# Position encoding built on chip from compact row and column tables, with normalised tokens kept apart from the raw ones and the spill of x moved later in the modulation stage

A Trainium2 kernel in raw Bass, reviewed for correctness before it was run.

## The reference

~~~python
import jax, jax.numpy as jnp
from jax import lax
import numpy as np
D_MODEL = 2048
BATCH = 1
SEQ = 128
DEPTH = 1
DEC_BATCH = 1
DEC_SEQ = 512
PAST_LEN = 128
GRID_W = 64
N_MOD = 6
EPS = 1e-6
DN_HEADS = 8
DN_DK = 128
DN_DV = 128
DN_CHUNK = 64
CONV_K = 3
QK_W = DN_HEADS * DN_DK
V_W = DN_HEADS * DN_DV
GM_GROUPS = 8
GM_CH = 128
GM_WIDTH = GM_GROUPS * GM_CH
GM_CHUNK = 128
N_IN = 2 * QK_W + 2 * V_W + 4 * DN_HEADS + 2 * GM_WIDTH + 2 * D_MODEL
PEER_HEADS = 8
PEER_NKEYS = 128
PEER_EXPERTS = PEER_NKEYS * PEER_NKEYS
PEER_DKEY = 256
PEER_TOPK = 16
PEER_TOKEN_BLOCK = 128
kernel_name = "hybrid_deltanet_gmlp_peer_diffusion_step"
def rmsnorm(x, w):
    xf = x.astype(jnp.float32)
    y = xf * lax.rsqrt(jnp.mean(xf * xf, axis=-1, keepdims=True) + EPS)
    return (y * w.astype(jnp.float32)).astype(x.dtype)
def l2norm(x):
    xf = x.astype(jnp.float32)
    return (xf * lax.rsqrt(jnp.sum(xf * xf, axis=-1, keepdims=True) + EPS)).astype(x.dtype)
def split_last(a, sizes):
    return jnp.split(a, np.cumsum(sizes)[:-1].tolist(), axis=-1)
def grid_pos_embed(T, dtype):
    rows = T // GRID_W
    r, col = jnp.meshgrid(jnp.arange(rows, dtype=jnp.float32), jnp.arange(GRID_W, dtype=jnp.float32), indexing='ij')
    quarter = D_MODEL // 4
    freq = 1.0 / (10000.0 ** (jnp.arange(quarter, dtype=jnp.float32) / quarter))
    def enc(p):
        ang = p.reshape(-1, 1) * freq
        return jnp.concatenate([jnp.sin(ang), jnp.cos(ang)], axis=-1)
    return jnp.concatenate([enc(r), enc(col)], axis=-1).astype(dtype)
def adaln(cond, w_mod, b_mod):
    m = jax.nn.silu(cond) @ w_mod + b_mod
    return m.reshape(cond.shape[0], N_MOD, D_MODEL)
def short_conv(x, w):
    C = x.shape[-1]
    return lax.conv_general_dilated(x, w[:, None, :].astype(x.dtype), window_strides=(1,),
                                    padding=[(CONV_K // 2, CONV_K // 2)],
                                    dimension_numbers=('NWC', 'WIO', 'NWC'), feature_group_count=C)
def gated_delta_chunked(q, k, v, g, beta, s0):
    B, T, H, _ = q.shape
    n = T // DN_CHUNK
    f32 = jnp.float32
    def to_chunks(a):
        a = a.astype(f32).reshape((B, n, DN_CHUNK, H) + a.shape[3:])
        return jnp.moveaxis(a, (1, 3), (0, 2))
    qc = to_chunks(q) * (DN_DK ** -0.5)
    kc = to_chunks(k)
    vc = to_chunks(v)
    bc = to_chunks(beta)
    gc = jnp.cumsum(to_chunks(g), axis=-1)
    idx = jnp.arange(DN_CHUNK)
    causal = idx[:, None] >= idx[None, :]
    strict = idx[:, None] > idx[None, :]
    decay = jnp.exp(jnp.where(causal, gc[..., :, None] - gc[..., None, :], -jnp.inf))
    kb = kc * bc[..., None]
    m = jnp.where(strict, jnp.einsum('nbhid,nbhjd->nbhij', kb, kc) * decay, 0.0)
    tri = m + jnp.eye(DN_CHUNK, dtype=f32)
    rhs = jnp.concatenate([vc * bc[..., None], kb * jnp.exp(gc)[..., None]], axis=-1)
    sol = lax.linalg.triangular_solve(tri, rhs, left_side=True, lower=True, unit_diagonal=True)
    u_c, w_c = sol[..., :DN_DV], sol[..., DN_DV:]
    qk = jnp.einsum('nbhid,nbhjd->nbhij', qc, kc) * decay
    def step(S, xs):
        qi, ki, ui, wi, gi, qki = xs
        v_new = ui - jnp.einsum('bhcd,bhde->bhce', wi, S)
        o = (jnp.einsum('bhcd,bhde->bhce', qi * jnp.exp(gi)[..., None], S)
             + jnp.einsum('bhij,bhje->bhie', qki, v_new))
        glast = gi[..., -1]
        S = (S * jnp.exp(glast)[..., None, None]
             + jnp.einsum('bhcd,bhce->bhde', ki * jnp.exp(glast[..., None] - gi)[..., None], v_new))
        return S, o
    S, o = lax.scan(step, s0.astype(f32), (qc, kc, u_c, w_c, gc, qk))
    o = jnp.moveaxis(o, (0, 2), (1, 3)).reshape(B, T, H, DN_DV)
    return o.astype(v.dtype), S.astype(v.dtype)
def chunk_spatial_gate(u, vg, norm_w, w_s, b_s):
    B, T, _ = u.shape
    n = T // GM_CHUNK
    u = jax.nn.gelu(u)
    vg = rmsnorm(jax.nn.gelu(vg), norm_w).reshape(B, n, GM_CHUNK, GM_GROUPS, GM_CH)
    mixed = jnp.einsum('gts,bnsgc->bntgc', w_s, vg) + b_s.T[None, None, :, :, None]
    return u * mixed.reshape(B, T, GM_WIDTH)
def peer(h, w_query, sub_keys, expert_u, expert_v):
    B, T, D = h.shape
    q = jnp.einsum('btd,dhk->bthk', h, w_query).reshape(B, T, PEER_HEADS, 2, PEER_DKEY // 2)
    s = jnp.einsum('bthpk,hpnk->bthpn', q, sub_keys)
    sv, si = lax.top_k(s, PEER_TOPK)
    cand = (sv[..., 0, :, None] + sv[..., 1, None, :]).reshape(B, T, PEER_HEADS, PEER_TOPK * PEER_TOPK)
    cidx = (si[..., 0, :, None] * PEER_NKEYS + si[..., 1, None, :]).reshape(B, T, PEER_HEADS, PEER_TOPK * PEER_TOPK)
    best, pos = lax.top_k(cand, PEER_TOPK)
    eidx = jnp.take_along_axis(cidx, pos, axis=-1)
    gates = jax.nn.softmax(best.astype(jnp.float32), axis=-1).astype(h.dtype)
    nb = (B * T) // PEER_TOKEN_BLOCK
    hb = h.reshape(nb, PEER_TOKEN_BLOCK, D)
    ib = eidx.reshape(nb, PEER_TOKEN_BLOCK, PEER_HEADS * PEER_TOPK)
    gb = gates.reshape(nb, PEER_TOKEN_BLOCK, PEER_HEADS * PEER_TOPK)
    def block(args):
        hx, ix, gx = args
        act = jax.nn.gelu(jnp.einsum('nd,ned->ne', hx, expert_u[ix]))
        return jnp.einsum('ne,ned->nd', act * gx, expert_v[ix])
    return lax.map(block, (hb, ib, gb)).reshape(B, T, D)
def trunk_layer(x, mod, s0, lp):
    B, T, _ = x.shape
    sh1, sc1, gt1, sh2, sc2, gt2 = [mod[:, i, None, :] for i in range(N_MOD)]
    h = rmsnorm(x, lp['norm_mix']) * (1 + sc1) + sh1
    proj = h @ lp['w_in']
    qkv, z, bf, bb, af, ab, u, vg, ga, gb = split_last(
        proj, [2 * QK_W + V_W, V_W, DN_HEADS, DN_HEADS, DN_HEADS, DN_HEADS, GM_WIDTH, GM_WIDTH, D_MODEL, D_MODEL])
    qkv = jax.nn.silu(short_conv(qkv, lp['conv_w']))
    q, k, v = split_last(qkv, [QK_W, QK_W, V_W])
    q = l2norm(q.reshape(B, T, DN_HEADS, DN_DK))
    k = l2norm(k.reshape(B, T, DN_HEADS, DN_DK))
    v = v.reshape(B, T, DN_HEADS, DN_DV)
    beta = jax.nn.sigmoid(jnp.stack([bf, bb], 0).astype(jnp.float32))
    a = jnp.stack([af, ab], 0).astype(jnp.float32)
    g = (-jnp.exp(lp['dn_a_log'].astype(jnp.float32))[:, None, None, :]
         * jax.nn.softplus(a + lp['dn_dt_bias'].astype(jnp.float32)[:, None, None, :]))
    o_f, s_f = gated_delta_chunked(q, k, v, g[0], beta[0], s0[:, 0])
    flip = lambda t: jnp.flip(t, axis=1)
    o_b, s_b = gated_delta_chunked(flip(q), flip(k), flip(v), flip(g[1]), flip(beta[1]), s0[:, 1])
    o = o_f + flip(o_b)
    o = rmsnorm(o, lp['dn_norm']) * jax.nn.silu(z.reshape(B, T, DN_HEADS, DN_DV))
    p_a = o.reshape(B, T, V_W) @ lp['w_branch_a']
    p_b = chunk_spatial_gate(u, vg, lp['gm_norm'], lp['gm_w_s'], lp['gm_b_s']) @ lp['w_branch_b']
    merged = jax.nn.sigmoid(ga) * p_a + jax.nn.sigmoid(gb) * p_b
    x = x + gt1 * (merged @ lp['w_out'])
    h2 = rmsnorm(x, lp['norm_ffn']) * (1 + sc2) + sh2
    x = x + gt2 * peer(h2, lp['peer_w_query'], lp['peer_sub_keys'], lp['peer_u'], lp['peer_v'])
    return x, jnp.stack([s_f, s_b], axis=1)
def setup_inputs(seed: int = 0) -> dict:
    key = jax.random.key(seed)
    ks = jax.random.split(key, 32)
    f32 = jnp.float32
    L, D = DEPTH, D_MODEL
    nrm = lambda k, shape, scale: jax.random.normal(k, shape, f32) * scale
    dt = jnp.exp(jax.random.uniform(ks[11], (L, 2, DN_HEADS), f32, np.log(1e-3), np.log(1e-1)))
    return {
        'x_prompt': nrm(ks[0], (BATCH, SEQ, D), 1.0),
        'x_sample': nrm(ks[1], (DEC_BATCH, DEC_SEQ, D), 1.0),
        'state_delta': nrm(ks[2], (DEC_BATCH, DEPTH, 2, DN_HEADS, DN_DK, DN_DV), DN_DK ** -0.5),
        'c': nrm(ks[3], (DEC_BATCH, D), 1.0),
        'c_ctx': nrm(ks[4], (D,), 1.0),
        'w_mod': nrm(ks[5], (L, D, N_MOD * D), D ** -0.5),
        'b_mod': nrm(ks[6], (L, N_MOD * D), 0.02),
        'norm_mix': 1.0 + nrm(ks[7], (L, D), 0.02),
        'w_in': nrm(ks[8], (L, D, N_IN), D ** -0.5),
        'conv_w': nrm(ks[9], (L, CONV_K, 2 * QK_W + V_W), CONV_K ** -0.5),
        'dn_a_log': jnp.log(jax.random.uniform(ks[10], (L, 2, DN_HEADS), f32, 1.0, 16.0)),
        'dn_dt_bias': dt + jnp.log(-jnp.expm1(-dt)),
        'dn_norm': 1.0 + nrm(ks[12], (L, DN_DV), 0.02),
        'gm_norm': 1.0 + nrm(ks[13], (L, GM_WIDTH), 0.02),
        'gm_w_s': nrm(ks[14], (L, GM_GROUPS, GM_CHUNK, GM_CHUNK), GM_CHUNK ** -0.5),
        'gm_b_s': 1.0 + nrm(ks[15], (L, GM_GROUPS, GM_CHUNK), 0.02),
        'w_branch_a': nrm(ks[16], (L, V_W, D), V_W ** -0.5),
        'w_branch_b': nrm(ks[17], (L, GM_WIDTH, D), GM_WIDTH ** -0.5),
        'w_out': nrm(ks[18], (L, D, D), D ** -0.5),
        'norm_ffn': 1.0 + nrm(ks[19], (L, D), 0.02),
        'peer_w_query': nrm(ks[20], (L, D, PEER_HEADS, PEER_DKEY), D ** -0.5),
        'peer_sub_keys': nrm(ks[21], (L, PEER_HEADS, 2, PEER_NKEYS, PEER_DKEY // 2), (PEER_DKEY // 2) ** -0.5),
        'peer_u': nrm(ks[22], (L, PEER_EXPERTS, D), D ** -0.5),
        'peer_v': nrm(ks[23], (L, PEER_EXPERTS, D), PEER_HEADS ** -0.5),
        'norm_final': 1.0 + nrm(ks[24], (D,), 0.02),
    }
def reference(x_prompt, x_sample, state_delta, c, c_ctx, w_mod, b_mod, norm_mix, w_in, conv_w,
              dn_a_log, dn_dt_bias, dn_norm, gm_norm, gm_w_s, gm_b_s, w_branch_a, w_branch_b, w_out,
              norm_ffn, peer_w_query, peer_sub_keys, peer_u, peer_v, norm_final):
    xp = x_prompt
    xs = x_sample + grid_pos_embed(x_sample.shape[1], x_sample.dtype)[None]
    ctx_s0 = jnp.zeros((x_prompt.shape[0], 2, DN_HEADS, DN_DK, DN_DV), x_prompt.dtype)
    new_states = []
    for l in range(DEPTH):
        lp = {
            'norm_mix': norm_mix[l], 'w_in': w_in[l], 'conv_w': conv_w[l], 'dn_a_log': dn_a_log[l],
            'dn_dt_bias': dn_dt_bias[l], 'dn_norm': dn_norm[l], 'gm_norm': gm_norm[l], 'gm_w_s': gm_w_s[l],
            'gm_b_s': gm_b_s[l], 'w_branch_a': w_branch_a[l], 'w_branch_b': w_branch_b[l], 'w_out': w_out[l],
            'norm_ffn': norm_ffn[l], 'peer_w_query': peer_w_query[l], 'peer_sub_keys': peer_sub_keys[l],
            'peer_u': peer_u[l], 'peer_v': peer_v[l],
        }
        mod_ctx = adaln(c_ctx[None, :], w_mod[l], b_mod[l])
        mod_lat = adaln(c, w_mod[l], b_mod[l])
        xp, st = trunk_layer(xp, mod_ctx, ctx_s0, lp)
        new_states.append(st)
        xs, _ = trunk_layer(xs, mod_lat, state_delta[:, l], lp)
    y_prompt = rmsnorm(xp, norm_final)
    y_sample = rmsnorm(xs, norm_final)
    new_state_delta = jnp.stack(new_states, axis=1)
    return (y_prompt, y_sample, new_state_delta)
_drawn_inputs = setup_inputs
def setup_inputs(seed=0):
    import zlib
    import numpy as np
    out = dict(_drawn_inputs(seed))
    spreads = {}
    factors = {'dn_norm': 22.505,
     'gm_norm': 20.016,
     'gm_b_s': 22.832,
     'norm_ffn': 10.89,
     'norm_final': 8.146}
    for name, (base, spread) in spreads.items():
        noise = np.random.default_rng([zlib.crc32(name.encode()), seed]).standard_normal(out[name].shape)
        drawn = base * np.exp(spread * noise) if base else spread * noise
        out[name] = __import__('jax').numpy.asarray(drawn.astype(out[name].dtype))
    for name, factor in factors.items():
        out[name] = (out[name] * factor).astype(out[name].dtype)
    return out
~~~

## The kernel before

This version passed the check below.

Parts that the change does not touch are left out, as marked.

~~~python
import math
from contextlib import ExitStack
import numpy as np
import concourse.bass as bass
from concourse import mybir
from concourse.alu_op_type import AluOpType as ALU
ACT = mybir.ActivationFunctionType
AX_X = mybir.AxisListType.X
F32 = mybir.dt.float32
I32 = mybir.dt.int32
U32 = mybir.dt.uint32
P = 128
D = 2048
KD = D // P
NB = 5
NT = NB * P
LAT = NT - P
H = 8
HD = H * P
NMOD = 6
TOPK = 16
NKEYS = 128
EPS = 1e-6
COL = 512
TILE = 2048
LEVELS = 7
BIG = 1e30
LOWEST = -3.0e38
FULL = 4
FEW = 4
PAIRS = FULL * 16 + (16 - FULL) * FEW
SH1, SC1, GT1, SH2, SC2, GT2 = range(NMOD)
M_FIRST = 2 * D // COL
M_REST = 4 * D // COL
PICKS = P
DENSE = 224
SPARE = 2 * P - DENSE
PARTS = P // SPARE
HALF = 64
TOKENS = 8
GROUPS = DENSE // TOKENS
ROWS = 3 * 2 * PICKS + 2 * PICKS // PARTS
# ... lines 43 to 62 left out
RING, E, HL, C, DD, BG, ARENA = 0, 8192, 12288, 20480, 32768, 41216, 50176
def allocate(nc, ctx):
    def sb(name, shape, dtype=F32):
        return ctx.enter_context(nc.sbuf_tensor(f"{name}_sb", [P, *shape], dtype))
# ... lines 67 to 85 left out
    t.ps = ctx.enter_context(nc.psum_tensor("ps", [P, 8, COL], F32))
    t.mod_rows = nc.dram_tensor("mod_rows", (2, 4 * D), F32).ap()
    t.h_rows = nc.dram_tensor("h_rows", (P, 3 * D), F32).ap()
    t.x_rows = nc.dram_tensor("x_rows", (NB, P, D), F32).ap()
# ... lines 90 to 93 left out
    def sem(name):
        t.own.append(nc.alloc_semaphore(name, t.cleared.pop(0) if t.cleared else None))
# ... lines 96 to 194 left out
def mod_tile(pe, t, m):
    n, kq = m // 4, m % 4
    pe.wait_ge(t.mod_full[m % 3], 16 * (m // 3 + 1))
    if kq == 0:
        after(pe, t.mod_copied, n)
    modulate(pe, t.ps[:, 6, :], t, 4 * kq, t.mod_slot[m % 3], kq == 0, kq == 3).then_inc(t.mod_used, 1)
def mod_sum(pe, t, n):
    pe.wait_ge(t.mod_copied, n + 1)
    after(pe, t.mod_row, n)
    pe.matmul(t.ps[0:2, 7, :], t.sel[:, 0:2], t.mod_part, start=True, stop=True).then_inc(t.mod_summed, 1)
def mod_copy(act, nc, t, n):
    act.wait_ge(t.mod_used, 4 * n + 4)
# ... lines 207 to 216 left out
def mod_store(pool, t, n):
    pool.wait_ge(t.mod_row, n + 1)
    pool.dma_start(t.mod_rows[:, n * COL:(n + 1) * COL], t.mod_line).then_inc(t.mod_out[n % 2], 16)
def mod_feed(pool, t, a, m, store=True):
    if m + 3 < 4 * M_REST:
        mod_load(pool, t, a, m + 3)
# ... lines 223 to 270 left out
def weigh(dve, nc, t, e):
    seg, _, _ = of_row(t, e)
    n = seg.number + 1
    dve.wait_ge(t.gelu_done, n)
    nc.vector.tensor_tensor(seg.weight, seg.weight, seg.dots, ALU.mult).then_inc(t.weight_done, 1)
    dve.wait_ge(t.weight_done, n)
def use_row(dve, nc, t, e, rows):
    seg, p, adds = of_row(t, e)
    total = seg.total
    if not adds:
        nc.vector.tensor_tensor_reduce(rows, rows, total, 1.0, 0.0, ALU.mult, ALU.add,
                                       seg.dots[:, p:p + 1]).then_inc(t.rows_used, 1)
        return
    dve.wait_ge(t.rows_used, e)
    if p:
        nc.vector.scalar_tensor_tensor(out=total, in0=rows, scalar=seg.weight[:, p:p + 1], in1=total,
                                       op0=ALU.mult, op1=ALU.add).then_inc(t.rows_used, 1)
    else:
        nc.vector.tensor_scalar(total, rows, seg.weight[:, p:p + 1], None, ALU.mult).then_inc(t.rows_used, 1)
def use_rows(dve, nc, t, rows):
    for e in rows:
        slot, full, landed = t.place[e]
        dve.wait_ge(full, landed)
        if turns(t, e):
            weigh(dve, nc, t, e)
        use_row(dve, nc, t, e, slot)
def gelu_rows(act, nc, t, rows):
    for e in rows:
        if turns(t, e):
            seg, _, _ = of_row(t, e)
            act.wait_ge(t.rows_used, e)
            nc.scalar.activation(seg.dots, seg.dots, ACT.Gelu_apprx_tanh).then_inc(t.gelu_done, 1)
def modulation(nc, t, a):
    groups = M_FIRST
    tiles = 4 * groups
    x = [t.m[:, DD:DD + D]] + [t.m[:, C + i * D:C + (i + 1) * D] for i in range(NB - 1)]
    pos = [t.m[:, BG + i * D:BG + (i + 1) * D] for i in range(NB - 1)]
    part = [t.m[:, E + i * COL:E + (i + 1) * COL] for i in range(2)]
    bias = t.m[:, E + 1024:E + 1024 + 2 * KD]
    cond_in, pos_in, small_done, sel_step = (t.sem("mo_" + n) for n in ("cond_in", "pos_in", "small_done", "sel_step"))
    copied, turned = (t.sem("mo_" + n) for n in ("copied", "turned"))
    x_done, sumsq, rstd, xn_done, biased = (t.sem("mo_" + n) for n in ("x_done", "sumsq", "rstd", "xn_done", "biased"))
    ss, root, inv = t.stat[:, 48:53], t.stat[:, 53:58], t.stat[:, 58:63]
    with nc.Block() as block:
        @block.sync
        def _(sp):
            sp.dma_start(t.cond[:], a["cond"]).then_inc(cond_in, 16)
            sp.dma_start(t.ident[:], a["c_ident"]).then_inc(cond_in, 16)
            for n in range(tiles):
                load_tile(sp, t, a["w_mod"], n, n)
            for n in range(4):
                load_tile(sp, t, a["w_qkv"], tiles + n, n)
        @block.scalar
        def _(act):
            for b in range(NB):
                act.dma_start(x[b], a["x"][b]).then_inc(t.x_in, 16)
            for b in range(1, NB):
                act.dma_start(pos[b - 1], a["c_pos"][b - 1]).then_inc(pos_in, 16)
            act.dma_start(t.tri[:], a["c_tri"]).then_inc(t.x_in, 16)
            act.dma_start(t.small[:, 1:33], a["c_small"]).then_inc(t.x_in, 16)
            act.dma_start(t.small[:, 33:34], a["dn_norm"]).then_inc(t.x_in, 16)
            act.dma_start(t.cw[:], a["conv_w"]).then_inc(t.x_in, 16)
            act.dma_start(t.gate_const[:, 0:16], a["a_log"].partition_broadcast(P)).then_inc(t.x_in, 16)
            act.dma_start(t.gate_const[:, 16:32], a["dt_bias"].partition_broadcast(P)).then_inc(t.x_in, 16)
            act.dma_start(t.stat[:, 32:48], a["norm_mix"]).then_inc(t.x_in, 16)
            act.dma_start(bias, a["b_mod_t"]).then_inc(t.x_in, 16)
            act.wait_ge(cond_in, 32)
            act.wait_ge(small_done, 1)
            nc.scalar.activation(t.scond[:, :, 0:2], t.cond[:], ACT.Silu).then_inc(small_done, 1)
            def copy(n):
                tile_done(act, t, 4 * n + 3)
                after(act, turned, n - 1)
                nc.scalar.activation(part[n % 2], t.ps[:, n % 2, :], ACT.Copy).then_inc(copied, 1)
            act.wait_ge(t.x_in, 16 * 13)
            nc.scalar.activation(t.gate_const[:, 0:16], t.gate_const[:, 0:16], ACT.Exp).then_inc(t.init, 1)
            for b in range(NB):
                if b:
                    act.wait_ge(x_done, b)
                    act.dma_start(t.x_rows[b], x[b]).then_inc(t.x_spilled, 16)
                copy(b)
                nc.scalar.activation(t.ps[:, 4:8, :].rearrange("p a n -> p (a n)"), x[b],
                                     ACT.Square, accum_out=ss[:, b:b + 1]).then_inc(sumsq, 1)
                act.wait_ge(sumsq, b + 1)
            act.wait_ge(rstd, 1)
            nc.scalar.activation(root, root, ACT.Sqrt).then_inc(rstd, 1)
            for n in range(NB, groups):
                copy(n)
        @block.tensor
        def _(pe):
            def turn(n):
                pe.wait_ge(copied, n + 1)
                for j in range(4):
                    o = 2 * (4 * n + j)
                    mm = pe.matmul(t.ps[:, 2, o:o + 2], part[n % 2][:, j * P:(j + 1) * P], t.sel[:, 0:2],
                                   start=True, stop=True)
                mm.then_inc(turned, 1)
            pe.wait_ge(small_done, 2)
            pe.wait_ge(sel_step, 3)
            for n in range(groups):
                after(pe, copied, n - 1)
                for kq in range(4):
                    tile_full(pe, t, 4 * n + kq)
                    mm = modulate(pe, t.ps[:, n % 2, :], t, 4 * kq, tile_slot(t, 4 * n + kq), kq == 0, kq == 3)
                    mm.then_inc(t.tile_done, 1)
                if n:
                    turn(n - 1)
            turn(groups - 1)
        @block.vector
        def _(dve):
            nc.vector.memset(t.scond[:], 0.0).then_inc(small_done, 1)
            nc.vector.memset(t.ones[:], 1.0).then_inc(t.init, 1)
            nc.vector.memset(t.eps, EPS).then_inc(t.init, 1)
            nc.vector.memset(t.q_log, -0.5 * math.log(P)).then_inc(t.init, 1)
            dve.wait_ge(cond_in, 32)
            nc.vector.tensor_tensor(t.sel[:], t.ident[:, 0:32], t.ident[:, 32:64], ALU.add).then_inc(sel_step, 1)
            for j in (2, 3):
                dve.wait_ge(sel_step, j - 1)
                nc.vector.tensor_tensor(t.sel[:], t.sel[:], t.ident[:, 32 * j:32 * j + 32], ALU.add).then_inc(sel_step, 1)
            dve.wait_ge(t.x_in, 16 * 13)
            dve.wait_ge(pos_in, 64)
            for b in range(1, NB):
                nc.vector.tensor_tensor(x[b], x[b], pos[b - 1], ALU.add).then_inc(x_done, 1)
            dve.wait_ge(sumsq, NB)
            nc.vector.tensor_scalar(root, ss, 1.0 / D, EPS, ALU.mult, ALU.add).then_inc(rstd, 1)
            dve.wait_ge(rstd, 2)
            nc.vector.reciprocal(inv, root).then_inc(rstd, 1)
            dve.wait_ge(rstd, 3)
            dve.wait_ge(t.x_spilled, 64)
            for b in range(NB):
                nc.vector.tensor_scalar(x[b], x[b], inv[:, b:b + 1], None, ALU.mult).then_inc(xn_done, 1)
            dve.wait_ge(turned, groups)
            for i, out in ((0, t.shift1), (1, t.scale1)):
                nc.vector.tensor_tensor(out[:], t.ps[:, 2, 2 * KD * i:2 * KD * (i + 1)].rearrange("p (k c) -> p k c", c=2),
                                        wide(bias[:, KD * i:KD * (i + 1)], 2), ALU.add).then_inc(biased, 1)
            dve.wait_ge(biased, 2)
            nc.vector.scalar_tensor_tensor(out=t.scale1[:], in0=t.scale1[:], scalar=1.0, in1=wide(t.stat[:, 32:48], 2),
                                           op0=ALU.add, op1=ALU.mult).then_inc(t.init, 1)
    t.tiles += tiles
def mixer_input(nc, t, a):
    c, l = t.group[:2]
    x = [t.m[:, DD:DD + D]] + [t.m[:, C + i * D:C + (i + 1) * D] for i in range(NB - 1)]
    turned, lat_read, ctx_read = (t.sem("mi_" + n) for n in ("turned", "lat_read", "ctx_read"))
    with nc.Block() as block:
        @block.vector
        def _(dve):
            for k in range(KD):
                dve.wait_ge(turned, k + 1)
                nc.vector.tensor_scalar(l.h[:, k, :], t.ps[:, 2 * (k % 4), :], t.scale1[:, k, 1:2], t.shift1[:, k, 1:2],
                                        ALU.mult, ALU.add).then_inc(lat_read, 1)
        @block.scalar
        def _(act):
            for k in range(KD):
                act.wait_ge(turned, k + 1)
                nc.scalar.activation(c.h[:, k, :], t.ps[:, 2 * (k % 4) + 1, 0:P], ACT.Identity,
                                     bias=t.shift1[:, k, 0:1], scale=t.scale1[:, k, 0:1]).then_inc(ctx_read, 1)
        @block.tensor
        def _(pe):
            for k in range(KD):
                after(pe, lat_read, k - 3)
                after(pe, ctx_read, k - 3)
                for b in range(NB):
                    out = t.ps[:, 2 * (k % 4), (b - 1) * P:b * P] if b else t.ps[:, 2 * (k % 4) + 1, 0:P]
                    mm = pe.transpose(out, x[b][:, k * P:(k + 1) * P], t.ident[:])
                mm.then_inc(turned, 1)
        @block.gpsimd
        def _(pool):
            for m in range(3):
                mod_load(pool, t, a, m)
def qkv(nc, t, a, g, block):
    nt, nb, ctx = g.nt, g.nb, g.ctx
    h, heads = g.h, g.heads
    y = [g.d(i * nt, nt) for i in range(2)]
    s = [g.d((2 + i) * nt, nt) for i in range(2)]
    sq, norm = g.d(4 * nt, nt), g.d(5 * nt, nt)
    wg = g.d(6 * nt, KD * 32).rearrange("p (k n) -> p k n", k=KD)
    gate_part = g.d(6 * nt + KD * 32, nt)
    blocks = slice(g.first, g.first + nb)
    beta, log_decay, beg, gl = (x[:, blocks, :] for x in (t.beta, t.log_decay, t.beg, t.g))
    consts_in, conv_step, psum_read, silu_done, sq_done, norm_ps, norm_step, qk_done, gates_ps, gates = (
        t.sem("qk_" + n) for n in ("consts_in", "conv_step", "psum_read", "silu_done", "sq_done", "norm_ps", "norm_step",
                                   "qk_done", "gates_ps", "gates"))
    first_staged = t.sem("qk_first_staged")
    tiles, normed = 3 * H, 2 * H
    behind = take(t, [0] * tiles if ctx else [2] + [4, 5] * 10 + [4, 2, 0], 6)
    q, sums, raws = (18, 5, 4) if ctx else (4, 6, 7)
    raw = t.ps[:, raws, 0:32 * nb].rearrange("p (b n) -> p b n", b=nb)
# ... lines 457 to 479 left out
    def _(pe):
        def norm_sum(n):
# ... lines 482 to 484 left out
            after(pe, norm_step, 2 * (n - 2) + 1)
            pe.matmul(t.ps[:, 4 + n % 2, 0:nt], t.ones[:], sq, start=True, stop=True).then_inc(norm_ps, 1)
        def gate_sums():
            pe.wait_ge(consts_in, 32)
            if ctx:
                pe.wait_ge(norm_step, 2 * normed - 1)
            else:
                pe.wait_ge(t.mod_row, M_REST)
# ... lines 493 to 530 left out
    def _(dve):
        def conv(n):
# ... lines 533 to 535 left out
            after(dve, silu_done, n - 1)
            nc.vector.tensor_scalar(o, x, w[1], None, ALU.mult).then_inc(conv_step, 1)
            dve.wait_ge(conv_step, 2 * n + 1)
            nc.vector.scalar_tensor_tensor(out=o[:, 1:nt], in0=x[:, 0:nt - 1], scalar=w[0], in1=o[:, 1:nt],
# ... lines 540 to 583 left out
    def _(act):
# ... lines 585 to 594 left out
        for n in range(tiles):
# ... lines 596 to 600 left out
            if n < normed:
                after(act, qk_done, n - 1)
                nc.scalar.activation(s[n % 2], y[n % 2], ACT.Silu).then_inc(silu_done, 1)
                act.wait_ge(silu_done, n + 1)
                after(act, norm_ps, n)
                nc.scalar.activation(sq, s[n % 2], ACT.Square).then_inc(sq_done, 1)
            else:
                nc.scalar.activation(heads[:, n, :], y[n % 2], ACT.Silu).then_inc(silu_done, 1)
            gelu_rows(act, nc, t, behind[n])
            if n == q + 6 and not ctx:
                act.wait_ge(gates, 8)
                nc.scalar.activation(beg, log_decay, ACT.Exp).then_inc(gates, 1)
            if n == q + 1:
                act.wait_ge(gates_ps, 1)
                nc.scalar.activation(gate_part, t.ps[:, sums, 0:nt], ACT.Copy).then_inc(gates, 1)
            if n == q + 2:
# ... lines 617 to 619 left out
                act.wait_ge(gates, 3)
                nc.scalar.activation(log_decay, log_decay, ACT.Exp, scale=-1.0).then_inc(gates, 1)
                act.wait_ge(gates, 4)
                nc.scalar.activation(log_decay, log_decay, ACT.Ln, bias=1.0).then_inc(gates, 1)
        if ctx:
            mod_copy(act, nc, t, tiles // 4 - 1)
        if ctx:
            act.wait_ge(gates, 8)
            nc.scalar.activation(beg, log_decay, ACT.Exp).then_inc(gates, 1)
    t.tiles += tiles
def deltanet(nc, t, a, g, block):
# ... lines 631 to 666 left out
    order = [(r, j, j if r == 0 else nb - 1 - j) for r in range(2) for j in range(nb)]
    def tokens(ap, b):
        return ap[:, :, b * P:(b + 1) * P]
    @block.sync
# ... lines 671 to 696 left out
    def _(pool):
# ... lines 698 to 708 left out
        def state(n, r, j, b):
# ... lines 710 to 721 left out
            pool.wait_ge(s["state_scaled"], n + 1)
            nc.gpsimd.tensor_tensor(q, q, tokens(heads[:, 0:8], b), ALU.mult).then_inc(s["qd_done"], 1)
        def stage(n, r, j, b):
            after(pool, s["decay_ps"], n)
# ... lines 726 to 744 left out
    def _(pe):
        def products(out, lhs, rhs):
            for h in range(H):
                mm = pe.matmul(bank(out + h // 4)[:, h % 4], lhs[:, h], rhs(h), start=True, stop=True)
            return mm
        def turned(out, ap):
            for h in range(H):
                mm = pe.transpose(bank(out + h // 4)[:, h % 4], ap[:, h], t.ident[:])
# ... lines 753 to 772 left out
        def turn_m(n, r, j, b):
            pe.wait_ge(s["m_done"], 2 * n + 2)
            turned(6, m_).then_inc(s["mt_ps"], 1)
        def level(n, r, k):
            pe.wait_ge(s["level_masked"], 6 * n + k)
            for u in range(2):
                pe.wait_ge(s["x_done"], 13 * n + 1 + (2 * (k - 2) + u + 1 if k > 1 else 0))
                half_products(4, u, lev[:, k % 2], x_[n % 2]).then_inc(s["p_ps"], 1)
            for u in range(2):
# ... lines 782 to 785 left out
        def finish(n, r, j, b):
            for u in range(2):
                pe.wait_ge(s["x_done"], 13 * n + 12 + u)
                half_products(4, u, kbe, xt[n % 2]).then_inc(s["w_ps"], 1)
            if n + 1 < 2 * nb:
# ... lines 791 to 814 left out
        for n, at in enumerate(order):
            r, j, b = at
            pe.wait_ge(s["tok_done"], n + 1)
            turned(0, tokens(heads[:, 16:24], b)).then_inc(s["vtok_ps"], 1)
            after(pe, s["batch_done"], n)
            pe.wait_ge(s["mt_copied"], 2 * n + 2)
            turned(6, tokens(heads[:, 8:16], b)).then_inc(s["ktok_ps"], 1)
            for k in range(1, LEVELS):
                level(n, r, k)
# ... lines 824 to 830 left out
    def _(dve):
# ... lines 832 to 855 left out
        def begin(n, r, j, b):
# ... lines 857 to 866 left out
            step.sync()
            nc.vector.tensor_tensor(y, y, over(t.ident[:], H), ALU.add).then_inc(s["x_done"], 1)
        def level(n, r, k):
            for u in range(2):
                dve.wait_ge(s["q_ps"], 12 * n + 2 * (k - 1) + u + 1)
                dve.wait_ge(s["x_done"], 13 * n + 1 + 2 * (k - 1))
                if k < LEVELS - 1:
                    cols = changed(half(x_[n % 2], u), k, r)
                    nc.vector.tensor_tensor(cols, cols, compact(bank(2 + u), k, 1), ALU.add)
                cols = changed(half(xt[n % 2], u), k, 1 - r)
                nc.vector.tensor_tensor(cols, cols, compact(bank(2 + u), k, 0), ALU.add).then_inc(s["x_done"], 1)
        differences(0, *order[0])
        strict(0, *order[0])
# ... lines 880 to 912 left out
    def _(act):
        def root(n):
            act.wait_ge(s["decay_ps"], n + 1)
            nc.scalar.activation(qd[n % 2], banks(0), ACT.Exp).then_inc(s["er_done"], 1)
        def exponents(n):
            for u in range(2):
                for i, (ap, scale) in enumerate(((m_, -1.0), (qk[n % 2], 1.0))):
                    act.wait_ge(s["diff_done"], 5 * n + 2 * u + i + 1)
                    nc.scalar.activation(half(ap, u), half(ap, u), ACT.Exp, scale=scale).then_inc(s["exp_done"], 1)
            act.wait_ge(s["diff_done"], 5 * n + 5)
            nc.scalar.activation(tail, tail, ACT.Exp).then_inc(s["exp_done"], 1)
        def transposed(n):
            act.wait_ge(s["mt_ps"], n + 1)
# ... lines 926 to 949 left out
def branches(nc, t, a, g, block):
# ... lines 951 to 1113 left out
    def _(act):
        act.wait_ge(o_step, 2 * nb + 1)
        nc.scalar.activation(so, so, ACT.Sqrt).then_inc(o_root, 1)
        for n in range(H):
# ... lines 1118 to 1120 left out
            after(act, oT_read, n - 1)
            nc.scalar.activation(act_out[n % 2], t.ps[:, n % 4, 0:nt], ACT.Silu).then_inc(z_read, 1)
            gelu_rows(act, nc, t, z_behind[n])
        gelu_rows(act, nc, t, vg_behind)
# ... lines 1125 to 1147 left out
def merge(nc, t, a, g, block):
# ... lines 1149 to 1201 left out
    def _(act):
# ... lines 1203 to 1206 left out
        if nb == 1:
            act.dma_start(g.x[:, 0], a["x"][0] if ctx else t.x_rows[g.first]).then_inc(ahead, 16)
        if not ctx:
            act.dma_start(g.gt1, row(t, GT1, g.cond)).then_inc(ahead, 16)
        for n in range(KD):
            if ctx and n == 8:
# ... lines 1213 to 1243 left out
def merge_one(nc, t, a, g, block):
# ... lines 1245 to 1276 left out
    def _(pe):
        def turn(c):
            pe.wait_ge(sum_done, c + 1)
            after(pe, merged_done, c - 1)
            for k in range(4):
                mm = pe.transpose(t.ps[:, 4 + c % 2, k * P:(k + 1) * P], row_part[:, k * P:(k + 1) * P], t.ident[:])
            mm.then_inc(turned, 1)
        if not ctx:
            pe.wait_ge(t.u_read, H)
# ... lines 1286 to 1310 left out
    def _(act):
        def keep(c):
            act.wait_ge(turned, c + 1)
            nc.scalar.activation(merged[:, 4 * c:4 * c + 4, :],
                                 t.ps[:, 4 + c % 2, :].rearrange("p (k n) -> p k n", k=4),
                                 ACT.Copy).then_inc(merged_done, 1)
        if not ctx:
            act.wait_ge(t.mix_read, H)
        act.dma_start(g.x[:, 0], a["x"][0] if ctx else t.x_rows[g.first]).then_inc(ahead, 16)
        if not ctx:
            act.dma_start(g.gt1, row(t, GT1, g.cond)).then_inc(ahead, 16)
# ... lines 1322 to 1361 left out
def output_projection(nc, t, a, g, block):
# ... lines 1363 to 1386 left out
    def _(act):
# ... lines 1388 to 1391 left out
        if ctx:
            act.wait_ge(t.mod_out[0], 96)
            act.wait_ge(t.mod_out[1], 96)
            act.dma_start(g.gt1, row(t, GT1, g.cond)).then_inc(gt_in, 16)
        if last:
            for b in range(nb):
                act.dma_start(x[:, b], t.x_rows[g.first + b]).then_inc(x2_in, 16)
        act.dma_start(g.norm2, a["norm_ffn"].partition_broadcast(P)).then_inc(norm_in, 16)
        act.dma_start(g.scale2, row(t, SC2, g.cond)).then_inc(norm_in, 16)
        act.dma_start(g.shift2, row(t, SH2, g.cond)).then_inc(norm_in, 16)
        if last:
            act.dma_start(x_c, t.x_rows[0]).then_inc(fin_in, 16)
            act.dma_start(gt_c, row(t, GT2, 0)).then_inc(fin_in, 16)
            act.dma_start(norm_c, a["norm_final"].partition_broadcast(P)).then_inc(fin_in, 16)
# ... lines 1406 to 1420 left out
    def _(pe):
        if last:
            pe.wait_ge(t.part_step, KD)
        for c in range(4):
            for kq in range(4):
                tile_full(pe, t, 4 * c + kq)
                if ctx and c == 0 and kq >= 2:
                    pe.wait_ge(t.merged_done, kq + 1)
                for b in range(nb):
                    if kq == 0 and c >= 2:
# ... lines 1431 to 1476 left out
    def _(pool):
# ... lines 1478 to 1481 left out
        for c in range(4):
            for b in range(nb):
                pool.wait_ge(part_done, nb * c + b + 1)
                cols = x[:, b, c * COL:(c + 1) * COL]
                nc.gpsimd.tensor_tensor(cols, cols, part[:, b], ALU.add).then_inc(part_added, 1)
                if last:
                    gather_rows(pool, nc, t, a, behind, nb * c + b)
# ... lines 1489 to 1491 left out
def expert_input(nc, t, a, g, block):
# ... lines 1493 to 1498 left out
    def _(act):
        for b in range(nb):
            act.dma_start(t.x_rows[g.first + b], x[:, b]).then_inc(t.x_spilled, 16)
        act.wait_ge(rstd, 2)
        nc.scalar.activation(ss, ss, ACT.Sqrt).then_inc(rstd, 1)
        for b in range(nb):
            for k in range(4):
                act.wait_ge(turned, 4 * b + k + 1)
                nc.scalar.activation(h2t[:, 4 * k:4 * k + 4, b * P:(b + 1) * P],
                                     t.ps[:, 4 * (b % 2) + k, :].rearrange("p (k n) -> p k n", k=4),
                                     ACT.Copy).then_inc(copied, 1)
    @block.vector
    def _(dve):
# ... lines 1512 to 1518 left out
        for b in range(nb):
            for k in range(4):
                cols = slice(k * COL, (k + 1) * COL)
                nc.vector.scalar_tensor_tensor(out=h2[:, b, cols], in0=x[:, b, cols], scalar=ss[:, b:b + 1],
                                               in1=g.scale2[:, cols], op0=ALU.mult, op1=ALU.mult).then_inc(scaled, 1)
                dve.wait_ge(scaled, 4 * b + k + 1)
                nc.vector.tensor_tensor(h2[:, b, cols], h2[:, b, cols], g.shift2[:, cols],
                                        ALU.add).then_inc(h2_done, 1)
    @block.tensor
    def _(pe):
        for b in range(nb):
            for k in range(KD):
                if k % 4 == 0:
                    pe.wait_ge(h2_done, 4 * b + k // 4 + 1)
                if k % 4 == 0 and b >= 2:
                    pe.wait_ge(copied, 4 * (b - 2) + k // 4 + 1)
                mm = pe.transpose(t.ps[:, 4 * (b % 2) + k // 4, (k % 4) * P:(k % 4 + 1) * P],
                                  h2[:, b, k * P:(k + 1) * P], t.ident[:])
                if k % 4 == 3:
                    mm.then_inc(turned, 1)
def scores(nc, t, a, g, block):
    nb, nt, ctx, h2t = g.nb, g.nt, g.ctx, g.h2t
# ... lines 1541 to 1651 left out
    def soften(act):
        act.wait_ge(exp_done, 1)
        nc.scalar.activation(g.best, g.best, ACT.Exp).then_inc(exp_done, 1)
    t.near, t.soften = near, soften
    @block.scalar
# ... lines 1657 to 1675 left out
    def _(dve):
# ... lines 1677 to 1761 left out
        def nearest(h):
# ... lines 1763 to 1768 left out
            ins.then_inc(keys_done, 1)
        dve.wait_ge(t.x_spilled, 16 * (NB - 1 + g.first + nb))
        use_rows(dve, nc, t, behind[0])
        for h in range(H):
# ... lines 1773 to 1796 left out
def experts(nc, t, a, block):
# ... lines 1798 to 1894 left out
    def _(pe):
# ... lines 1896 to 1916 left out
        def spare_sum():
            pe.wait_ge(kept_done, 16)
            pe.wait_ge(t.rows_used, spare.stop)
            for k in range(4):
                pe.matmul(t.ps[0:SPARE, 4 + k, :], t.sel[:, 0:SPARE], spare.total[:, k * COL:(k + 1) * COL],
                          start=True, stop=True).then_inc(spare_ps, 1)
        def turn(q):
            pe.wait_ge(folded, max(8, 4 * q + 4))
            after(pe, joined, 2 * (q - 1))
            for i, (low, n) in enumerate(((0, P), (P, P - SPARE))):
                for c in range(4 * q, 4 * q + 4):
                    mm = pe.transpose(t.ps[0:n, turn_banks[q % 2][i], c % 4 * P:(c % 4 + 1) * P],
                                      kept[:, c, low:low + n], t.ident[:])
            mm.then_inc(turned, 1)
        def bank_free(h, c):
            b = bank_of[h][c]
# ... lines 1933 to 1990 left out
    def _(act):
# ... lines 1992 to 2002 left out
        def keep_keys():
# ... lines 2004 to 2009 left out
            for q in range(PARTS):
                to = slice(q * SPARE, (q + 1) * SPARE)
                cols = slice(P + q * SPARE, P + (q + 1) * SPARE)
                act.dma_start(spare.index[to], r.index[P - SPARE:P, cols]).then_inc(spare_in, 16)
                act.dma_start(spare.weight[to], r.weight[P - SPARE:P, cols]).then_inc(spare_in, 16)
                if q < PARTS - 1:
                    act.dma_start(spare.total[to], spare.total[P - SPARE:P]).then_inc(spare_in, 16)
# ... lines 2017 to 2038 left out
        def load_x(i):
            b, low, n = rows_of[i]
            act.dma_start(x[i][0:n], t.x_rows[b, low:low + n]).then_inc(x_in[i], 16)
        def square(i):
            seg, n = finals[i]
# ... lines 2044 to 2061 left out
        for h in range(2):
# ... lines 2063 to 2073 left out
            if h:
                act.wait_ge(gate_ps, 2 * GROUPS)
                act.wait_ge(t.x_spilled, 16 * (2 * NB - 1))
                act.dma_start(gt, row(t, GT2, 1)).then_inc(consts_in, 16)
                act.dma_start(norm, a["norm_final"].partition_broadcast(P)).then_inc(consts_in, 16)
# ... lines 2079 to 2116 left out
    def _(dve):
# ... lines 2118 to 2134 left out
        def gate(h, s):
            g = group_at[h].get(s - 1)
            if g is not None:
# ... lines 2138 to 2141 left out
                nc.vector.tensor_tensor(cols[:, 0:s], bank[:, 0:s], cols[:, 0:s], ALU.mult)
                nc.vector.tensor_copy(cols[:, s:HALF], bank[:, s:HALF]).then_inc(gated, 1)
            n = settled(h, s)
            if n:
# ... lines 2146 to 2149 left out
        def combine(i):
# ... lines 2151 to 2157 left out
            dve.wait_ge(fin_step, 4 * i + 1)
            dve.wait_ge(x_in[i], 16)
            nc.vector.tensor_tensor(y, y, x[i][0:n], ALU.add).then_inc(fin_step, 1)
        def scale(i):
# ... lines 2162 to 2170 left out
        def join(q):
            dve.wait_ge(turned, q + 1)
            for i, (out, n) in enumerate(dense):
                dve.wait_ge(x_in[3 + i], 16)
                cols = out[0:n, q * COL:(q + 1) * COL]
                nc.vector.tensor_tensor(cols, t.ps[0:n, turn_banks[q % 2][i], :], cols, ALU.add).then_inc(joined, 1)
        for h in range(2):
            for s in range(HALF):
# ... lines 2179 to 2211 left out
def build(nc, a):
    with ExitStack() as ctx:
# ... lines 2214 to 2216 left out
        def retire():
# ... lines 2218 to 2220 left out
            for sem in t.own:
                nc.gpsimd.sem_clear(sem)
                nc.release_semaphore(sem)
# ... lines 2224 to 2249 left out
            output_projection(nc, t, a, lead, block)
            expert_input(nc, t, a, lead, block)
            scores(nc, t, a, lead, block)
            merge(nc, t, a, rest, block)
            output_projection(nc, t, a, rest, block)
            expert_input(nc, t, a, rest, block)
            scores(nc, t, a, rest, block)
            experts(nc, t, a, block)
def feature_tiles(w):
    k, n = w.shape
    return np.ascontiguousarray(w.reshape(k // P, P, n // P, P).transpose(2, 1, 0, 3)).reshape(n // P, P, k)
def row_tiles(w):
    n, kq = w.shape[1] // COL, w.shape[0] // (4 * P)
    return np.ascontiguousarray(w.reshape(kq, 4, P, n, COL).transpose(3, 0, 2, 1, 4)).reshape(kq * n, P, TILE)
def constants():
    i = np.arange(P)
    ident = np.eye(P, dtype=np.float32)
    tri = np.stack([i[:, None] <= i[None, :], i[:, None] >= i[None, :]], 1).astype(np.float32)
    lower = []
    for level in range(LEVELS):
        b = 2 ** level
        half = (i // b) % 2
        lower.append(-((i[:, None] // (2 * b) == i[None, :] // (2 * b)) & (half[:, None] == 1) & (half[None, :] == 0)).astype(np.float32))
    masks = np.stack([np.stack(lower), np.stack([m.T for m in lower])])
    strict = i[:, None] > i[None, :]
    above = np.stack([np.where(strict, 0, BIG), np.where(strict.T, 0, BIG)])
    below = np.stack([np.where(strict.T | (ident > 0), 0, -BIG), np.where(strict | (ident > 0), 0, -BIG)])
    masks = np.concatenate([masks.transpose(2, 0, 1, 3).reshape(P, -1), above.transpose(1, 0, 2).reshape(P, -1),
                            below.transpose(1, 0, 2).reshape(P, -1)], 1).astype(np.float32)
    small = np.concatenate([np.tile(np.arange(16), (P, 1)), np.tile(np.repeat([P ** -0.5, 1.0], H), (P, 1))], 1)
    tokens = np.arange(LAT)
    quarter = D // 4
    freq = (1.0 / (np.float32(10000.0) ** (np.arange(quarter, dtype=np.float32) / np.float32(quarter)))).astype(np.float32)
    def enc(p):
        ang = p.astype(np.float32)[:, None] * freq
        return np.concatenate([np.sin(ang), np.cos(ang)], 1)
    pos = np.concatenate([enc(tokens // 64), enc(tokens % 64)], 1).astype(np.float32)
    return {"c_iota": np.tile(np.arange(P, dtype=np.float32), (P, 1)), "c_ident": ident, "c_tri": tri.reshape(P, 2 * P), "c_masks": masks,
            "c_small": small.astype(np.float32), "c_pos": pos.reshape(NB - 1, P, D)}
def lay_out(i):
    w = i["w_in"][0]
    at = np.cumsum([0, 3 * HD, HD, 4 * H, HD, HD, D, D])
    qkv_w, z_w, gates_w, u_w, vg_w, ga_w, gb_w = (w[:, x:y] for x, y in zip(at[:-1], at[1:]))
    cond = np.stack([i["c_ctx"], i["c"][0]])
    row = lambda x: np.ascontiguousarray(x).reshape(1, -1)
    return {
        "x": np.concatenate([i["x_prompt"].reshape(1, P, D), i["x_sample"].reshape(NB - 1, P, D)]),
        "cond": np.ascontiguousarray(cond.reshape(2, KD, P).transpose(2, 1, 0)),
        "w_mod": row_tiles(i["w_mod"][0]), "b_mod": row(i["b_mod"][0]),
        "b_mod_t": np.ascontiguousarray(i["b_mod"][0][0:2 * D].reshape(2 * KD, P).T),
        "norm_mix": np.ascontiguousarray(i["norm_mix"][0].reshape(KD, P).T),
        "w_qkv": feature_tiles(qkv_w), "w_z": feature_tiles(z_w), "w_u": feature_tiles(u_w),
        "w_vg": row_tiles(vg_w), "w_ga": feature_tiles(ga_w), "w_gb": feature_tiles(gb_w),
        "w_gates": np.ascontiguousarray(gates_w.reshape(KD, P, 4 * H).transpose(1, 0, 2)).reshape(P, KD * 4 * H),
        "conv_w": np.ascontiguousarray(i["conv_w"][0].reshape(3, 3 * H, P).transpose(2, 1, 0)).reshape(P, 9 * H),
        "a_log": row(i["dn_a_log"][0]), "dt_bias": row(i["dn_dt_bias"][0]),
        "dn_norm": i["dn_norm"][0].reshape(P, 1),
        "state": i["state_delta"][0, 0],
        "gm_norm": row(i["gm_norm"][0]),
        "gm_w_s": np.ascontiguousarray(i["gm_w_s"][0].transpose(2, 0, 1)).reshape(P, HD),
        "gm_b_s": row(i["gm_b_s"][0]),
        "w_ga_r": row_tiles(ga_w), "w_gb_r": row_tiles(gb_w), "w_a_r": row_tiles(i["w_branch_a"][0]),
        "w_b_r": row_tiles(i["w_branch_b"][0]),
        "w_a": feature_tiles(i["w_branch_a"][0]), "w_b": feature_tiles(i["w_branch_b"][0]),
        "w_out": row_tiles(i["w_out"][0]), "norm_ffn": row(i["norm_ffn"][0]),
        "w_query": feature_tiles(i["peer_w_query"][0].reshape(D, D)),
        "sub_keys": np.ascontiguousarray(i["peer_sub_keys"][0].reshape(2 * H, NKEYS, P).transpose(2, 0, 1)).reshape(P, 2 * HD),
        "peer_u": i["peer_u"][0], "peer_v": i["peer_v"][0],
        "peer_ut": feature_tiles(i["peer_u"][0].T),
        "norm_final": row(i["norm_final"]),
        **constants(),
    }
OUTS = {"y": (NT, D), "new_state": (2, H, P, P)}
def kernel(**inputs):
    import concourse.bacc as bacc
# ... lines 2325 to 2327 left out
    a = {k: nc.dram_tensor(k, v.shape, F32, kind="ExternalInput").ap() for k, v in arrays.items()}
    a |= {k: nc.dram_tensor(k, v, F32, kind="ExternalOutput").ap() for k, v in OUTS.items()}
# ... lines 2330 to 2334 left out
~~~

## The change

The stage stops loading a 4 MiB position table. It loads a column table shared by all four latent blocks and eight row encodings. A two-row one-hot matmul spreads the row encodings over the partitions into a spare PSUM bank, and VectorE adds them into x. The normalised blocks go to separate buffers, so the spill of raw x no longer stands before normalisation. It is issued late and awaited at the end of the mixer input stage. The conditioning `Silu` also moves ahead of the bulk loads, so TensorE can start sooner.

~~~diff
--- before.py
+++ after.py
@@ -303,13 +303,18 @@
 def modulation(nc, t, a):
     groups = M_FIRST
     tiles = 4 * groups
     x = [t.m[:, DD:DD + D]] + [t.m[:, C + i * D:C + (i + 1) * D] for i in range(NB - 1)]
-    pos = [t.m[:, BG + i * D:BG + (i + 1) * D] for i in range(NB - 1)]
+    normed = x[0:1] + [t.m[:, o:o + D] for o in (DD + D, DD + 2 * D, DD + 3 * D, E + D)]
+    t.normed = normed
+    row_enc = t.m[0:2, BG:BG + (NB - 1) * D // 2].rearrange("p (b n) -> p b n", b=NB - 1)
+    which = t.m[0:2, BG + 4096:BG + 4096 + P]
+    col_enc = t.m[:, BG + 5120:BG + 5120 + D // 2]
     part = [t.m[:, E + i * COL:E + (i + 1) * COL] for i in range(2)]
     bias = t.m[:, E + 1024:E + 1024 + 2 * KD]
     cond_in, pos_in, small_done, sel_step = (t.sem("mo_" + n) for n in ("cond_in", "pos_in", "small_done", "sel_step"))
-    copied, turned = (t.sem("mo_" + n) for n in ("copied", "turned"))
+    copied, turned, row_ps, row_read, rows_in = (t.sem("mo_" + n) for n in (
+        "copied", "turned", "row_ps", "row_read", "rows_in"))
     x_done, sumsq, rstd, xn_done, biased = (t.sem("mo_" + n) for n in ("x_done", "sumsq", "rstd", "xn_done", "biased"))
     ss, root, inv = t.stat[:, 48:53], t.stat[:, 53:58], t.stat[:, 58:63]
     with nc.Block() as block:
         @block.sync
@@ -321,41 +326,47 @@
             for n in range(4):
                 load_tile(sp, t, a["w_qkv"], tiles + n, n)
         @block.scalar
         def _(act):
+            act.wait_ge(cond_in, 32)
+            act.wait_ge(small_done, 1)
+            nc.scalar.activation(t.scond[:, :, 0:2], t.cond[:], ACT.Silu).then_inc(small_done, 1)
+            act.dma_start(row_enc, a["c_row_enc"]).then_inc(pos_in, 16)
+            act.dma_start(which, a["c_which"]).then_inc(pos_in, 16)
+            act.dma_start(col_enc, a["c_col_enc"]).then_inc(pos_in, 16)
             for b in range(NB):
-                act.dma_start(x[b], a["x"][b]).then_inc(t.x_in, 16)
-            for b in range(1, NB):
-                act.dma_start(pos[b - 1], a["c_pos"][b - 1]).then_inc(pos_in, 16)
+                act.dma_start(x[b], a["x"][b]).then_inc(rows_in, 16)
             act.dma_start(t.tri[:], a["c_tri"]).then_inc(t.x_in, 16)
             act.dma_start(t.small[:, 1:33], a["c_small"]).then_inc(t.x_in, 16)
             act.dma_start(t.small[:, 33:34], a["dn_norm"]).then_inc(t.x_in, 16)
             act.dma_start(t.cw[:], a["conv_w"]).then_inc(t.x_in, 16)
             act.dma_start(t.gate_const[:, 0:16], a["a_log"].partition_broadcast(P)).then_inc(t.x_in, 16)
             act.dma_start(t.gate_const[:, 16:32], a["dt_bias"].partition_broadcast(P)).then_inc(t.x_in, 16)
             act.dma_start(t.stat[:, 32:48], a["norm_mix"]).then_inc(t.x_in, 16)
             act.dma_start(bias, a["b_mod_t"]).then_inc(t.x_in, 16)
-            act.wait_ge(cond_in, 32)
-            act.wait_ge(small_done, 1)
-            nc.scalar.activation(t.scond[:, :, 0:2], t.cond[:], ACT.Silu).then_inc(small_done, 1)
             def copy(n):
                 tile_done(act, t, 4 * n + 3)
                 after(act, turned, n - 1)
                 nc.scalar.activation(part[n % 2], t.ps[:, n % 2, :], ACT.Copy).then_inc(copied, 1)
-            act.wait_ge(t.x_in, 16 * 13)
-            nc.scalar.activation(t.gate_const[:, 0:16], t.gate_const[:, 0:16], ACT.Exp).then_inc(t.init, 1)
             for b in range(NB):
+                copy(b)
                 if b:
+                    act.wait_ge(row_read, 2 * b)
                     act.wait_ge(x_done, b)
-                    act.dma_start(t.x_rows[b], x[b]).then_inc(t.x_spilled, 16)
-                copy(b)
+                else:
+                    act.wait_ge(rows_in, 16 * NB)
                 nc.scalar.activation(t.ps[:, 4:8, :].rearrange("p a n -> p (a n)"), x[b],
                                      ACT.Square, accum_out=ss[:, b:b + 1]).then_inc(sumsq, 1)
                 act.wait_ge(sumsq, b + 1)
             act.wait_ge(rstd, 1)
             nc.scalar.activation(root, root, ACT.Sqrt).then_inc(rstd, 1)
             for n in range(NB, groups):
                 copy(n)
+                if n == groups - 2:
+                    for b in range(1, NB):
+                        act.dma_start(t.x_rows[b], x[b]).then_inc(t.x_spilled, 16)
+            act.wait_ge(t.x_in, 16 * 8)
+            nc.scalar.activation(t.gate_const[:, 0:16], t.gate_const[:, 0:16], ACT.Exp).then_inc(t.init, 1)
         @block.tensor
         def _(pe):
             def turn(n):
                 pe.wait_ge(copied, n + 1)
@@ -363,16 +374,25 @@
                     o = 2 * (4 * n + j)
                     mm = pe.matmul(t.ps[:, 2, o:o + 2], part[n % 2][:, j * P:(j + 1) * P], t.sel[:, 0:2],
                                    start=True, stop=True)
                 mm.then_inc(turned, 1)
+            def encode(i):
+                if i == 0:
+                    pe.wait_ge(pos_in, 48)
+                else:
+                    pe.wait_ge(row_read, i)
+                pe.matmul(t.ps[:, 3, :], which, row_enc[:, i // 2, i % 2 * COL:(i % 2 + 1) * COL],
+                          start=True, stop=True).then_inc(row_ps, 1)
             pe.wait_ge(small_done, 2)
             pe.wait_ge(sel_step, 3)
             for n in range(groups):
                 after(pe, copied, n - 1)
                 for kq in range(4):
                     tile_full(pe, t, 4 * n + kq)
                     mm = modulate(pe, t.ps[:, n % 2, :], t, 4 * kq, tile_slot(t, 4 * n + kq), kq == 0, kq == 3)
                     mm.then_inc(t.tile_done, 1)
+                    if 0 < n < 3:
+                        encode(4 * n + kq - 4)
                 if n:
                     turn(n - 1)
             turn(groups - 1)
         @block.vector
@@ -385,21 +405,25 @@
             nc.vector.tensor_tensor(t.sel[:], t.ident[:, 0:32], t.ident[:, 32:64], ALU.add).then_inc(sel_step, 1)
             for j in (2, 3):
                 dve.wait_ge(sel_step, j - 1)
                 nc.vector.tensor_tensor(t.sel[:], t.sel[:], t.ident[:, 32 * j:32 * j + 32], ALU.add).then_inc(sel_step, 1)
-            dve.wait_ge(t.x_in, 16 * 13)
-            dve.wait_ge(pos_in, 64)
+            dve.wait_ge(rows_in, 16 * NB)
+            dve.wait_ge(pos_in, 48)
             for b in range(1, NB):
-                nc.vector.tensor_tensor(x[b], x[b], pos[b - 1], ALU.add).then_inc(x_done, 1)
+                for i in range(2):
+                    dve.wait_ge(row_ps, 2 * b + i - 1)
+                    cols = x[b][:, i * COL:(i + 1) * COL]
+                    nc.vector.tensor_tensor(cols, t.ps[:, 3, :], cols, ALU.add).then_inc(row_read, 1)
+                nc.vector.tensor_tensor(x[b][:, D // 2:D], x[b][:, D // 2:D], col_enc, ALU.add).then_inc(x_done, 1)
             dve.wait_ge(sumsq, NB)
             nc.vector.tensor_scalar(root, ss, 1.0 / D, EPS, ALU.mult, ALU.add).then_inc(rstd, 1)
             dve.wait_ge(rstd, 2)
             nc.vector.reciprocal(inv, root).then_inc(rstd, 1)
             dve.wait_ge(rstd, 3)
-            dve.wait_ge(t.x_spilled, 64)
             for b in range(NB):
-                nc.vector.tensor_scalar(x[b], x[b], inv[:, b:b + 1], None, ALU.mult).then_inc(xn_done, 1)
+                nc.vector.tensor_scalar(normed[b], x[b], inv[:, b:b + 1], None, ALU.mult).then_inc(xn_done, 1)
             dve.wait_ge(turned, groups)
+            dve.wait_ge(t.x_in, 16 * 8)
             for i, out in ((0, t.shift1), (1, t.scale1)):
                 nc.vector.tensor_tensor(out[:], t.ps[:, 2, 2 * KD * i:2 * KD * (i + 1)].rearrange("p (k c) -> p k c", c=2),
                                         wide(bias[:, KD * i:KD * (i + 1)], 2), ALU.add).then_inc(biased, 1)
             dve.wait_ge(biased, 2)
@@ -407,17 +431,18 @@
                                            op0=ALU.add, op1=ALU.mult).then_inc(t.init, 1)
     t.tiles += tiles
 def mixer_input(nc, t, a):
     c, l = t.group[:2]
-    x = [t.m[:, DD:DD + D]] + [t.m[:, C + i * D:C + (i + 1) * D] for i in range(NB - 1)]
+    x = t.normed
     turned, lat_read, ctx_read = (t.sem("mi_" + n) for n in ("turned", "lat_read", "ctx_read"))
     with nc.Block() as block:
         @block.vector
         def _(dve):
             for k in range(KD):
                 dve.wait_ge(turned, k + 1)
                 nc.vector.tensor_scalar(l.h[:, k, :], t.ps[:, 2 * (k % 4), :], t.scale1[:, k, 1:2], t.shift1[:, k, 1:2],
                                         ALU.mult, ALU.add).then_inc(lat_read, 1)
+            dve.wait_ge(t.x_spilled, 16 * (NB - 1))
         @block.scalar
         def _(act):
             for k in range(KD):
                 act.wait_ge(turned, k + 1)
@@ -2282,11 +2307,13 @@
     freq = (1.0 / (np.float32(10000.0) ** (np.arange(quarter, dtype=np.float32) / np.float32(quarter)))).astype(np.float32)
     def enc(p):
         ang = p.astype(np.float32)[:, None] * freq
         return np.concatenate([np.sin(ang), np.cos(ang)], 1)
-    pos = np.concatenate([enc(tokens // 64), enc(tokens % 64)], 1).astype(np.float32)
+    rows, cols = enc(tokens // 64).astype(np.float32), enc(tokens % 64).astype(np.float32)
+    which = (np.arange(P)[None, :] // 64 == np.arange(2)[:, None]).astype(np.float32)
     return {"c_iota": np.tile(np.arange(P, dtype=np.float32), (P, 1)), "c_ident": ident, "c_tri": tri.reshape(P, 2 * P), "c_masks": masks,
-            "c_small": small.astype(np.float32), "c_pos": pos.reshape(NB - 1, P, D)}
+            "c_small": small.astype(np.float32), "c_which": which, "c_col_enc": np.ascontiguousarray(cols[0:P]),
+            "c_row_enc": np.ascontiguousarray(rows[::64].reshape(NB - 1, 2, D // 2).transpose(1, 0, 2))}
 def lay_out(i):
     w = i["w_in"][0]
     at = np.cumsum([0, 3 * HD, HD, 4 * H, HD, HD, D, D])
     qkv_w, z_w, gates_w, u_w, vg_w, ga_w, gb_w = (w[:, x:y] for x, y in zip(at[:-1], at[1:]))
~~~

## The check

The check is the build for the chip, then a run in the instruction-level simulator with its race detector on. The run must end, and the outputs must be finite and agree with the reference within bounds. The ways it can end:

A. it passes
B. a data race: two accesses to the same memory (SBUF, PSUM or DRAM) that nothing orders, a PSUM bank conflict among them
C. a semaphore race: a wait that different increments can meet, or an increment or clear that is not ordered with a wait and can change what the wait sees
D. deadlock or hang: instructions wait on each other for ever, whether the build finds the cycle, the simulator stops, or the run times out
E. NaN or inf turns up in an output or on the way
F. wrong values: finite, but they differ from the reference by more than the check allows
G. a read of memory that was never written or still holds another tile's data, or an access out of bounds
H. the build refuses the kernel: no space, an operand or instruction that the hardware rules do not allow, or a check of the builder such as low-precision accumulation
I. the chip stops the program with an error

## The review, before the run

**Encoding values.** `rows[::64].reshape(4, 2, 1024).transpose(1, 0, 2)` puts row 2b+w at partition w, block b. `which[w, tok]` is 1 where `tok // 64 == w`. The matmul with K=2 therefore gives each token its own row encoding. `cols[0:P]` holds for every block because 128 is a multiple of 64. Columns 0–1023 take the row part and 1024–2047 take `col_enc`, as before. Only partitions 0–1 of `row_enc` and `which` are read, and the DMAs write both.

**PSUM bank 3.** Modulation uses banks 0–1, `turn` uses bank 2 and the Square scratch uses banks 4–7, so bank 3 is free. `encode` runs for n = 1, 2 with indices 0..7, eight in all. Index i waits for `row_read >= i`. VectorE waits for `row_ps >= 2 * b + i - 1`, which is 1..8. Writes and reads alternate strictly. The encode matmul falls inside a modulation accumulation group, but in another bank. By the Trainium skill's PSUM page, `start=True` clears only its own bank's bits.

**Cycles.** VectorE's position adds depend on `rows_in`, `pos_in`, `sel_step` and `row_ps`, and of ScalarE's copies only on `copy(0)`, which `turn(0)` waits for before `encode(4)`. ScalarE runs `copy(b)` before it waits for `row_read >= 2b` and `x_done >= b`. For b = 4 this needs `encode(7)` at n = 2, which TensorE has passed by tile group 4. Later, `copy(5)` stands behind `Sqrt`, which needs only `sumsq` = 5 and VectorE's `rstd`. No cycle is left.

**Counts.**
- `rows_in`: 5 DMAs, waited at 80.
- `pos_in`: 3 DMAs, waited at 48.
- `t.x_in`: tri, small, dn_norm, cw, a_log, dt_bias, norm_mix and bias make 8, waited at 128 by both ScalarE and VectorE before use.
- `x_spilled`: still 64 from this stage, issued once at n = 6, so later totals such as `16 * (2 * NB - 1)` are unchanged.

**x[b].** The first half is signalled by `row_read` and the second by `x_done`. ScalarE waits for both before Square. The same waits order the spill DMAs that ScalarE issues later. VectorE's reread for normalisation is ordered through `sumsq`. Only `normed[0]` is in place, and x[0] is not spilled here.

**Spill in flight.** The DMAs read C..C+8192 and may run on into `mixer_input`. The old mixer input read its source from that same range while writing `l.h` and `c.h`, so those outputs were likely already clear of it. `dve.wait_ge(t.x_spilled, 16 * (NB - 1))` precedes the block's end. Later writers of C and later readers of `x_rows` are therefore ordered behind it.

**Arena ranges.**
- `normed[1..3]` take 34816..40960, below BG at 41216.
- `normed[4]` takes 10240..12288, above `part` and `bias`, which end at 9248, and just below HL.
- HL is 8192 wide, exactly 16×512, which fits `l.h`.
- `row_enc`, `which` and `col_enc` end at BG+6144, inside the old position area.

**Least trust.** The new `normed` ranges are also read during `mixer_input`, where ScalarE writes `c.h` and GpSimd prefetches three `mod_slot` tiles. Those addresses are in lines not shown. If the slots lay in DD+D..DD+4D, there would be a data race. The old position table filled BG, and the prefetch waits for the next block, which fits the slots being in BG. Choosing E+D rather than E fits `c.h` being at E. Neither is proved. An unseen wait on `t.x_in` above 128 would hang, but later blocks follow a barrier and should need none.

**Numerics.** One-hot fp32 products add a zero to the encoding, so x should match the old sum. Rstd and normalisation are the same arithmetic with a new destination.

Chances: A 80%, B 9%, C 2%, D 3%, E 1%, F 2%, G 1%, H 2%, I 0%.

Forecast: A

## The result

The version passed the check. It also gave the right result on a Trainium2 chip.

## Which parts matter

Each of these was run through the same check:

- the change without its part at lines 344 to 358 (from `act.wait_ge(t.x_in, 16 * 13)`) of the kernel before: deadlocked ("DeadlockException: Deadlock detected! / simulate(): machine quiescent with 37 timeline(s) still parked — deadlock: /   core 0 I-144: parked on SemWait { wait: SyncWait { sync_type: semaphore, id: 105, ant_name: Some("x_in"), wait_mode: sem_ge_imm, wait_value: Some(208), wait_reg: None }, receive_overhead_ns: 8 }")

## Why

**Load counts.** Before the change, five `x` loads and eight small loads all raised `t.x_in`, so `16 * 13` = 208 was reachable. The change moves the five `x` loads to `rows_in` and leaves eight on `t.x_in`, which is 128. ScalarE and VectorE now wait for `16 * 8`, and `rows_in` is awaited at `16 * NB` = 80.

The run without lines 344 to 358 decides how much this matters. That run keeps ScalarE's old `act.wait_ge(t.x_in, 16 * 13)`. In ScalarE's code order the eight `t.x_in` loads come first and the wait follows. No printed line adds the missing 80, and the tool reports a wait on `x_in` with `wait_value: Some(208)`. This is a shortage of increments rather than a ring of waits. ScalarE never reaches `copy(0)`, and TensorE's `turn(0)`, which comes later, needs `copied` at 1.

**Bank 3.** TensorE writes it and VectorE reads it. `encode(4 * n + kq - 4)` under `0 < n < 3` gives indices 0 to 7. For i > 0, `pe.wait_ge(row_read, i)` holds each write until the previous read is done. VectorE's `dve.wait_ge(row_ps, 2 * b + i - 1)` runs through 1 to 8. Without the `row_read` wait, a write could meet a read of the same bank (not run).

**The blocks of x.** The first half of `x[b]` is signalled by `row_read` and the second by `x_done`. For b above 0, ScalarE waits for both at `2 * b` and `b` before `Square`, and it later issues the spill DMAs itself. VectorE normalises after `sumsq` reaches 5. The old wait for the spill could go because `normed[1]` to `normed[4]` lie outside `x`. Only `normed[0]` is in place, and this stage does not spill `x[0]`. An in-place write to the other blocks would have raced with the spill (not run).

**The spill.** `groups` is 8, so `if n == groups - 2` is true once, at n = 6. Four DMAs give 64, the same total as before. `dve.wait_ge(t.x_spilled, 16 * (NB - 1))` now closes VectorE's part of `mixer_input`. During that stage the DMAs may still read C to C+8192, which the old version's transposes also read there. The addresses of `l.h` and `c.h` are not printed, so the pass under the race detector is the evidence that the stage's writers keep clear of it.

**Late constants.** VectorE reads `bias` and `t.stat[:, 32:48]` after its own new `dve.wait_ge(t.x_in, 16 * 8)`. The early wait for 208 used to cover these reads. Dropping it without a replacement would have left them unordered with their loads (not run).

**Addresses.** `normed[1..3]` occupy 34816 to 40960, below BG at 41216. `normed[4]` occupies 10240 to 12288, above `bias`, which ends at 9248, and up to HL. The layout of `c.h` and the mod slots is not printed. The pass under the race detector is the evidence that no unordered access there meets the new ranges.

**Values.** Each token's one-hot column selects one row encoding, and 128 is a multiple of 64, so one `col_enc` serves all four blocks.

**Not settled.** The left-out part also changes the order of copy and spill, adds the `row_read` wait and moves `Exp`. Its run stops at the first of these lines, so it says nothing of the rest. Bit equality with the old sums is not shown, nor is any gain in speed.

## On a chip

The chip run gave the right result, so this version is not left open there. The check's race detector counts a PSUM bank conflict among the data races, and the version passed it; the Trainium skill's page "PSUM — Partial Sum Buffer" says colliding reads can return wrong data. The safety of bank 3 rests on the `row_ps`/`row_read` alternation in the code, and nothing shown measures the time saved.

## The review in hindsight

The forecast of A was right. The step that the further run tests is the count of `t.x_in`: "tri, small, dn_norm, cw, a_log, dt_bias, norm_mix and bias make 8, waited at 128 by both ScalarE and VectorE before use". The run with ScalarE's old wait put back parked on exactly this semaphore at 208, so the count does matter; that run tests no other step.

The bank 3 trace, with eight encodes against eight reads, also holds against the code. The spill argument fits the printed code, though it leans on where `l.h` and `c.h` lie, which is not printed. The place named for least trust was the address ranges in `mixer_input`. That was reasonable, because the layout of `c.h` and the mod slots could not be read. The review said that neither was proved, and the check reported no race there. No step of the review is contradicted by the runs.

## What to carry to other kernels

When a change moves some DMAs from one semaphore to another, recount every wait on the old semaphore in every engine's stream. A wait left at a total that the remaining increments cannot reach parks for ever, as the 208 on `x_in` did. When an early broad wait is narrowed, find each later read it used to cover and give that read its own wait. When one PSUM bank passes between TensorE and another engine, write out the index of each write and each read: the skill's PSUM page says that overlap on one bank and quadrant is an error.
